# A change to a kernel

A Trainium2 kernel in raw Bass. Each change is traced through the code before it is run; then its result is given, and at the end why.

## The inputs

From the reference program:

~~~python
D_MODEL = 1024
BATCH = 1
SEQ = 256
DEPTH = 1
SB_HEADS = 8
SB_HEAD_DIM = 64
SB_WIDTH = SB_HEADS * SB_HEAD_DIM
SB_BLOCK = 128
POOL_WINDOWS = (2, 4, 8, 16)
POOL_GROUPS = 4
POOL_GROUP_DIM = 64
POOL_WIDTH = POOL_GROUPS * POOL_GROUP_DIM
GM_GROUPS = 4
GM_GROUP_DIM = 64
GM_WIDTH = GM_GROUPS * GM_GROUP_DIM
GM_CHUNK = 128
N_BRANCH = 3
D_FF = 4 * D_MODEL
RMS_EPS = 1e-6
IN_SIZES = (SB_WIDTH, SB_WIDTH, SB_WIDTH, POOL_WIDTH, GM_WIDTH, GM_WIDTH, N_BRANCH * D_MODEL)
D_IN = sum(IN_SIZES)
IN_SPLITS = tuple(int(s) for s in np.cumsum(IN_SIZES)[:-1])
DEPTH_2 = 2
N_MIXERS = 2
N_CONV_LAYERS = (DEPTH_2 + 1) // 2
N_ATTN_LAYERS = DEPTH_2 // 2
N_HEADS = 16
HEAD_DIM = D_MODEL // N_HEADS
MOBA_BLOCK = 256
MOBA_TOP_K = 3
Q_CHUNK = 64
CONV_WIDTH = 31
D_FF_2 = 4 * D_MODEL
N_MOD = 6
EPS = 1e-6
_drawn_inputs = setup_inputs
def setup_inputs(seed=0):
    out = dict(first_inputs(seed))
    for name, value in second_inputs(seed + 1).items():
        if name != "x":
            out[name + "_2"] = value
    return out
def setup_inputs(seed=0):
    import zlib
    import numpy as np
    out = dict(_drawn_inputs(seed))
    spreads = {}
    factors = {'gm_gain': 4.664,
     'b_spatial': 3.01,
     'mix_norm_g_2': 3.805,
     'conv_b_in_2': 8.0,
     'conv_dw_b_2': 8.0,
     'conv_ln_g_2': 4.692,
     'conv_ln_b_2': 8.0,
     'conv_b_out_2': 8.0,
     'attn_q_norm_g_2': 8.0,
     'attn_k_norm_g_2': 8.0}
    for name, (base, spread) in spreads.items():
        noise = np.random.default_rng([zlib.crc32(name.encode()), seed]).standard_normal(out[name].shape)
        drawn = base * np.exp(spread * noise) if base else spread * noise
        out[name] = __import__('jax').numpy.asarray(drawn.astype(out[name].dtype))
    for name, factor in factors.items():
        out[name] = (out[name] * factor).astype(out[name].dtype)
    return out
~~~

## The kernel

This version passes the check below. Parts that the changes do not touch are left out, as marked.

~~~python
from contextlib import ExitStack
import numpy as np
import concourse.bass as bass
from concourse import mybir
ALU = mybir.AluOpType
ACT = mybir.ActivationFunctionType
AX = mybir.AxisListType
F32 = mybir.dt.float32
F32R = mybir.dt.float32r
I32 = mybir.dt.int32
P = 128
SEQ = 256
# ... lines 13 to 73 left out
def build_kernel(nc, x, w_in, w_pool, pool_scale, gm_gain, w_spatial, b_spatial, w_br_sb, w_br_pool,
# ... lines 75 to 80 left out
    with ctx:
# ... lines 82 to 96 left out
        hi = place("hi", [P, RING, UNIT], F32R)
        lo = place("lo", [P, RING, UNIT], F32R)
        X = place("X", [P, TT, D])
        hTh = place("hTh", [P, KT, SEQ], F32R)
        hTl = place("hTl", [P, KT, SEQ], F32R)
        hid_area = area("hid", 16384)
        cst = place("cst", [P, C_END])
        pcol = place("pcol", [P, N_PCOL])
        modT = place("modT", [P, 96])
        cond = place("cond", [P, 16])
        stat = place("stat", [P, 352])
        zero_r = place("zero_r", [P, P], F32R)
        qk_gain = place("qk_gain", [P, 2])
        ada_area = area("ada", 16384)
        row_area = area("rows", 12288)
        acc_area = area("acc", 2048)
        big = area("big", 33600)
        assert size[0] <= nc.sbuf_usable_end
# ... lines 115 to 121 stand in the diff
        row_c = row_area("row_c", 8192, [P, D])
        diag_n = big("diag_n", 0, [P, TT, P])
# ... lines 124 to 129 stand in the diff
        prow = big("prow", 16384, [P, 2, P])
        dwrow = big("dwrow", 24576, [P, 2, P])
        wsrow = big("wsrow", 18432, [P, 4, P])
        gate = big("gate", 0, [P, 6, TT, 512])
        qT = big("qT", 24576, [P, 4, SEQ])
        kT = big("kT", 28672, [P, 4, SEQ])
        gv_sq = big("gv_sq", 16384, [P, SEQ])
        gm_row = big("gm_row", 20480, [P, SEQ])
        vS = ada_area("vS", 0, [P, TT, 512])
        sbt = ada_area("sbt", 4096, [P, 2, 3, 384])
        gt = ada_area("gt", 4096, [P, 3, 512])
        gv = ada_area("gv", 13312, [P, TT, SEQ])
        wpd = big("wpd", 21504, [P, 2, P])
        wsT = row_area("wsT", 0, [P, 4, P])
        pp = row_area("pp", 2048, [P, 2, 16 + SEQ])
        pa = row_area("pa", 4224, [P, 2, 16 + SEQ])
        pb = row_area("pb", 6400, [P, 2, 16 + SEQ])
        gu = row_area("gu", 8576, [P, 2, SEQ])
        bsp = row_area("bsp", 10624, [P, 2, P])
        inv = big("inv", 22528, [P, 2, SEQ])
        u_pad = big("u_pad", 0, [P, 2, 2, U_COLS])
        taps4 = big("taps4", 4608, [P, 3, 2, STRIPS, REP_COLS])
        cmean = big("cmean", 32064, [P, SEQ])
# ... lines 153 to 157 left out
        cshift = acc_area("cshift", 0, [P, SEQ])
        crstd = acc_area("crstd", 1024, [P, SEQ])
        dw_sel = ada_area("dw_sel", 0, [P, 2, TAP_GROUPS, 2 * STRIPS, CH])
        Qs = big("Qs", 0, [P, TT, D])
        Ks = big("Ks", 8192, [P, TT, D])
        Vs = big("Vs", 16384, [P, TT, D])
        aS = hid_area("aS", 0, [P, 4, 2, 384])
        aT = big("aT", 24576, [P, 2, 2, 384])
        qT2 = ada_area("qT2", 0, [P, KT, SEQ])
        kT2 = ada_area("kT2", 8192, [P, KT, SEQ])
        ps = ctx.enter_context(nc.psum_tensor("ps", [P, 8, 512], F32))
# ... lines 169 to 186 left out
        ada_step = sem("ada_step")
        ada_cols = sem("ada_cols")
        ada_kept = sem("ada_kept")
# ... lines 190 to 310 left out
        def slot_of(u, j):
            return (u if j is None else j) % RING
        def load(sp, n, src, j=None):
# ... lines 314 to 320 left out
        def unit_w(pe, u, j, act_h, act_l, k0, bank, first, nk=4, half=None):
# ... lines 322 to 325 left out
            for k4 in range(0, nk, 4):
                if k4 and half is not None:
                    pe.wait_ge(*half)
                for ct in range(UNIT // nk // P):
                    o = ps[:, bank + ct // 2, (ct % 2) * SEQ:(ct % 2 + 1) * SEQ]
                    c = slice(ct * P, (ct + 1) * P)
                    for k in range(k4, k4 + 4):
                        mm(pe, o, wh[:, k, c], act_h[:, k0 + k], first and k == 0 and ct % 2 == 0)
# ... lines 334 to 338 left out
        def unit_x(pe, u, j, act_h, act_l, k0, outs, first, nk=4, cols=512, final=False, need=None):
# ... lines 340 to 344 left out
            for tt in range(TT):
                t = slice(tt * P, (tt + 1) * P)
                for c in range(parts):
                    o = outs(tt, c)
                    n = slice(c * cols, (c + 1) * cols)
                    for k in range(nk):
                        if need is not None and tt == 0 and c == 0:
                            pe.wait_ge(hT_lo, need + k0 + k + 1)
                        mm(pe, o, act_h[:, k0 + k, t], wh[:, k, n], first and k == 0)
# ... lines 354 to 358 left out
        def transposes(pe, src, ready, diag=None):
            for k in range(KT):
                if k % 4 == 0:
                    pe.wait_ge(*ready[k // 4])
                for tt in range(TT):
                    o = tr_bank(k)[:, tt * P:(tt + 1) * P]
                    if diag is None:
# ... lines 366 to 372 left out
        def hT_act(act, fill, b, scale, bias, mod=None):
            if mod is None:
# ... lines 375 to 390 left out
        def hT_dve(dve, fill, b, scale, bias, mod=None):
            if mod is None:
                for k in range(KT):
                    if k % 2 == 0:
                        dve.wait_ge(hT_hi, 8 * b + k + 2)
                    if scale is None:
# ... lines 397 to 415 left out
        def link(dve, ins):
            links["dve"] += 1
            ins.then_inc(dve_chain, 1)
            dve.wait_ge(dve_chain, links["dve"])
        def link_act(act, ins):
            links["act"] += 1
            ins.then_inc(act_chain, 1)
            act.wait_ge(act_chain, links["act"])
        def link_pool(pool, ins):
            links["pool"] += 1
            ins.then_inc(pool_chain, 1)
            pool.wait_ge(pool_chain, links["pool"])
        def rsqrt(dve, y, ss, v, a, n, ss2=None):
            if ss2 is None:
# ... lines 430 to 439 left out
            for _ in range(3):
# ... lines 441 to 480 left out
        def norm_act(act, norm, fill, b, free, scale, bias, mod=None, before=None):
# ... lines 482 to 486 left out
            elif norm > 2:
# ... lines 488 to 505 left out
            if before is not None:
# ... lines 507 to 527 left out
        def stay_warm(n, bank=7):
            for _ in range(n):
# ... lines 530 to 540 left out
        def y_ready(eng, which, last, tt, c):
            if c == 0:
                eng.wait_ge(used, last)
            elif tt == 0:
# ... lines 545 to 564 left out
                    if tt:
                        rstd_fast(dve, POST_ROOT[which], 1, 1, 1)
                    else:
                        rstd(dve, 1, tt)
                    nc.vector.scalar_tensor_tensor(out=X[:, tt], in0=(y_tmp, sqr)[tt][:],
                                                   scalar=rstd_col(1, tt), in1=X[:, tt], op0=ALU.mult,
                                                   op1=ALU.add).then_inc(x_ver, 1)
        def gated_dve(dve, which, last, row, norm=True):
            for tt, c in QUARTERS:
                y_ready(dve, which, last, tt, c)
                y, x = y_half(tt, c), halves(X, tt)[c]
                link(dve, nc.vector.tensor_tensor(y, y_bank(tt, c), row[:, 512 * c:512 * c + 512], ALU.mult))
                ins = nc.vector.tensor_tensor(x, x, y, ALU.add)
                if c == 0:
                    ins.then_inc(x_half, 1)
                    dve.wait_ge(x_half, 2 * (which - 2) + tt + 1)
                    continue
                ins.then_inc(x_ver, 1)
# ... lines 583 to 589 stand in the diff
                                        modT[:, m:m + 1].broadcast_to([P, P]), ident,
                                        start=True, stop=True)
            last.then_inc(row_bc, 1)
        def keep_row(act, layer, i):
            act.wait_ge(row_bc, 2 * layer + i + 1)
            nc.scalar.activation((row_a, row_b)[i][:], pair(6).rearrange("p b n -> p (b n)"),
                                 ACT.Copy).then_inc(row_kept, 1)
        def hid(t, c):
            return t[:, 4 * (c % 2):4 * (c % 2) + 4]
        def mlp_pe(pe, m):
            u0 = U_MLP[m]
            pe.wait_ge(hT_lo, 8 * (2, 5, 8)[m] + 4)
            unit_w(pe, u0, None, hTh, hTl, 0, 4, True)
            pe.wait_ge(hT_lo, 8 * (2, 5, 8)[m] + 8)
            unit_w(pe, u0 + 1, None, hTh, hTl, 4, 4, False)
# ... lines 605 to 615 stand in the diff
                    unit_x(pe, u + h, j + h, hid(hidh, par_), hid(hidl, par_), 0,
                           lambda tt, c, h=h: y_bank(tt, h), False, final=final and h == 1)
                    if after[h] is not None:
                        after[h]()
            with nc.tensor.Fori(0, 3, 1) as i:
# ... lines 621 to 636 stand in the diff
            def relu_of(chunk):
                nc.scalar.activation(relu[:], ps[:, 4:6].rearrange("p b n -> p (b n)"),
                                     ACT.Relu).then_inc(relu_done, 1)
            def hi_of(par_, chunk):
                act.wait_ge(sq_done, chunk + 1)
                nc.scalar.activation(hid(hidh, par_).rearrange("p k n -> p (k n)"), sqr[:],
                                     ACT.Copy).then_inc(hid_hi, 1)
            act_step(act, u0)
            act.wait_ge(used, u0 + 2)
            relu_of(8 * m)
            act_step(act, u0 + 1)
            hi_of(0, 8 * m)
            def body(u, s, js, chunk):
                for j in js:
                    if j % 4 == 1 and j < len(js) - 1:
                        act.wait_ge(used, u + (j + 1))
                        relu_of(chunk + j // 4)
                    act_step(act, u + j, j=s + j)
                    if j % 4 == 1 and j < len(js) - 1:
                        hi_of(1 - j // 4, chunk + j // 4)
            with nc.scalar.Fori(0, 3, 1) as i:
                body(8 * i + (u0 + 2), u0 + 2, range(8), 2 * i + (8 * m + 1))
            body(u0 + 26, u0 + 26, range(4) if m < 2 else range(3), 8 * m + 7)
            if m:
                keep_row(act, m - 1, 1)
        def mlp_pool(pool, m):
            def square(chunk, free):
                pool.wait_ge(relu_done, chunk + 1)
                if free:
                    pool.wait_ge(hid_lo, chunk)
                nc.gpsimd.tensor_tensor(sqr[:], relu[:], relu[:], ALU.mult).then_inc(sq_done, 1)
# ... lines 668 to 710 stand in the diff
        def mlp_dve(dve, m):
            u0 = U_MLP[m]
            def lo_of(par_, chunk):
                dve.wait_ge(hid_hi, chunk + 1)
                nc.vector.tensor_tensor(hid(hidl, par_).rearrange("p k n -> p (k n)"), sqr[:],
                                        hid(hidh, par_).rearrange("p k n -> p (k n)").bitcast(F32),
                                        ALU.subtract).then_inc(hid_lo, 1)
            dve_step(dve, u0)
            dve_step(dve, u0 + 1)
            ada_keep(dve, ADA_HEAD[m])
# ... lines 721 to 739 stand in the diff
                if j == 2:
                    ada_keep(dve, ADA_TAIL[m])
        def mlp_sp(sp, m, w1, w2, ada_free):
            u0 = U_MLP[m]
            v1, v2 = rows3(w1), rows3(w2)
            def first(n, j, c, h):
                load(sp, n, v1[:, 4 * h:4 * h + 4, bass.ds(c * 512, 512)], j)
            def second(n, j, c, h):
                load(sp, n, v2[:, bass.ds(c * 4, 4), h * 512:h * 512 + 512], j)
            for h in range(2):
                first(u0 + h, u0 + h, 0, h)
            for h in range(2):
                first(u0 + 2 + h, u0 + 2 + h, 1, h)
            sp.wait_ge(*ada_free)
            for h in range(2):
                ada_load(sp, ADA_HEAD[m], h)
            for h in range(2):
# ... lines 757 to 767 stand in the diff
        ada_bT = par("ada_b", 0, 96)
        qsq = big("qsq", 24576, [P, TT, 512])
        PAIRS = AT_HEADS // 2
        query_tiles = (slice(0, P), slice(P, 384))
        softmax_rows = [(i, c) for c in query_tiles for i in range(2)]
        def s_col(pair_, j, n):
            at = 320 + 16 * (pair_ % 2) + j
            return stat[:, at:at + n]
        def mod_shift(layer, vec, k):
            return modT[:, (layer * 6 + vec) * 8 + k:(layer * 6 + vec) * 8 + k + 1]
        def mod_scale(layer, vec, k):
            return mod_shift(layer, vec + 1, k)
        PAR_SRC = (("g_mix_pre", g_mix_pre), ("g_ff_pre", g_ff_pre), ("mix_g", mix_norm_g_2),
                   ("mlp_g", mlp_norm_g_2), ("conv_b_in", conv_b_in_2), ("conv_dw_b", conv_dw_b_2),
                   ("conv_ln_g", conv_ln_g_2), ("conv_ln_b", conv_ln_b_2), ("pool_scale", pool_scale),
                   ("c", c_2), ("ada_b", ada_b_2))
        N_PAR_DMAS = (len(PAR_SRC) - 1, 2)
        N_MISC_DMAS = 10
# ... lines 786 to 806 left out
        def _(sp):
# ... lines 808 to 811 left out
                sp.dma_start(wsrow[:], w_spatial[0].rearrange("g t p -> t g p")).then_inc(par_in[1], 16)
            def misc_loads():
                sp.dma_start(inv[:], inv_count).then_inc(misc_in, 16)
                sp.dma_start(gm_row[:], row(gm_gain[0])).then_inc(misc_in, 16)
                sp.wait_ge(pad_ok, 1)
                for g in range(4):
                    r = slice(HD * (g % 2), HD * (g % 2) + HD)
                    sp.dma_start(bsp[r, g // 2], b_spatial[0, g].partition_broadcast(HD)).then_inc(misc_in, 16)
                    sp.dma_start(wpd[r, g // 2, r], w_pool[0, g]).then_inc(misc_in, 16)
                for i, g in enumerate((attn_q_norm_g_2, attn_k_norm_g_2)):
                    for half in range(2):
                        sp.dma_start(qk_gain[HD * half:HD * half + HD, i:i + 1],
                                     g.rearrange("a d -> d a")).then_inc(qk_gain_in, 16)
            win = rows3(w_in[0])
            for c in range(4):
                for h in range(2):
                    load(sp, 2 * c + h, win[:, 4 * h:4 * h + 4, 512 * c:512 * c + 512])
                    if c == 0 and h == 0:
# ... lines 830 to 840 stand in the diff
                    n = 2304 + 512 * c
                    load(sp, U_GATE + 2 * c + h, win[:, 4 * h:4 * h + 4, n:n + 512])
            for c in range(2):
                load(sp, U_BR + c, rows3(w_br_sb[0])[:, :, 512 * c:512 * c + 512])
            load(sp, U_BR + 2, rows3(w_br_pool[0]))
            load(sp, U_BR + 3, rows3(w_br_gm[0]))
            def square(first, w):
                for c in range(2):
                    for h in range(2):
                        load(sp, first + 2 * c + h, rows3(w)[:, 4 * h:4 * h + 4, 512 * c:512 * c + 512])
            square(U_OUT, w_out[0])
            sp.wait_ge(z_done, SB_HEADS)
            for q in range(TAP_GROUPS):
                n = min(4, TAPS - 4 * q)
                r = CH * (q % 4)
                sp.dma_start(dwrow[r:r + CH, q // 4, 0:CH * n].rearrange("g (s c) -> g s c", c=CH),
                             conv_dw_2[0, 4 * q:4 * q + n].rearrange("s (g c) -> g s c", c=CH)).then_inc(dw_in, 16)
            mlp_sp(sp, 0, w_ff_in[0], w_ff_out[0], (o_lo, 8))
# ... lines 859 to 868 left out
                    for t in range(4):
                        sp.dma_start(taps4[CH * t:CH * t + CH, c % 3, :, j, :],
                                     u_pad[CH * j:CH * j + CH, c % 2, :, t:t + REP_COLS]).then_inc(
                                         taps_landed[c % 3], 16)
            for c in range(4):
                for h in range(2):
                    cin(c, h)
            spread(0)
            for c in range(2):
                cout(c, 0)
            spread(1)
            for c in range(2):
                cout(c, 1)
            spread(2)
            spread(3)
            mlp_sp(sp, 1, mlp_w1_2[0], mlp_w2_2[0], (conv_pe, CHUNKS))
            for c in range(6):
# ... lines 886 to 893 stand in the diff
                sp.wait_ge(x_ver, 2 * 5 + tt + 1)
                sp.dma_start(out[0, tt * P:(tt + 1) * P, :], X[:, tt]).then_inc(out_sem, 16)
            sp.wait_ge(out_sem, 32)
        @block.tensor
        def _(pe):
            pe.wait_ge(par_in[0], 16 * N_PAR_DMAS[0])
            pe.wait_ge(cst_in, 16)
            nc.tensor.transpose(ps[:, 0, 0:N_MISC], prow[0:N_MISC, 0], ident[0:N_MISC, 0:N_MISC]).then_inc(
                par_tr, 1)
            norm_pe(pe, 0)
            def other_parameters():
                pe.wait_ge(par_in[1], 16 * N_PAR_DMAS[1])
                nc.tensor.transpose(ps[:, 7, 0:96], prow[0:96, 1], ident[0:96, 0:96])
                for g in range(4):
                    last = nc.tensor.transpose(ps[:, 6, g * P:(g + 1) * P], wsrow[:, g], ident)
                last.then_inc(par_tr, 1)
            for c, bank in ((0, 0), (1, 2)):
                if c == 0:
                    pe.wait_ge(hT_lo, 4)
                unit_w(pe, 2 * c, None, hTh, hTl, 0, bank, True)
                if c == 0:
                    pe.wait_ge(hT_lo, 8)
                    other_parameters()
# ... lines 917 to 928 stand in the diff
            def scores(h):
                if h == 0:
                    pe.wait_ge(qkv_kept, 2)
                if h >= 2:
                    pe.wait_ge(arg_done, h - 1)
                r = slice(HD * (h % 2), HD * (h % 2) + HD)
                k = h // 2
                nc.tensor.matmul(ps[:, 4 + h % 2, 0:SEQ], kT[r, k, 0:P], qT[r, k, :], start=True,
                                 stop=False, skip_group_check=True)
                nc.tensor.matmul(ps[:, 4 + h % 2, SEQ:384], kT[r, k, P:SEQ], qT[r, k, P:SEQ],
                                 start=False, stop=False, skip_group_check=True).then_inc(z_done, 1)
            def suffix(h):
                pe.wait_ge(lnot_done, h + 1)
                if h >= 1:
                    pe.wait_ge(arg_done, h)
                t = sbt[:, h % 2, 1]
                mm(pe, ps[:, 6, 0:SEQ], tri, t[:, 0:SEQ], True)
# ... lines 946 to 956 left out
            for s in range(12):
# ... lines 958 to 962 left out
                elif s == 2:
                    pe.wait_ge(gelu_dve, 4)
                elif s % 2 == 0:
# ... lines 966 to 990 left out
            for c in range(2):
                pe.wait_ge(gate_kept, 5 + c)
                unit_x(pe, U_BR + c, None, hidh, hidl, 0, lambda tt, _, c=c: ps[:, 2 * c + tt], True)
# ... lines 994 to 999 left out
            def square(first, b, whole=False, between=lambda: None):
                for c in range(2):
                    if c:
                        between()
                    for h in range(2):
                        if c == 0:
                            pe.wait_ge(hT_lo, 8 * b + (8 if whole else 4 * h + 4))
                        unit_x(pe, first + 2 * c + h, None, hTh, hTl, 4 * h,
                               lambda tt, _, c=c: y_bank(tt, c), h == 0, final=c == 1 and h == 1)
            def square_by_rows(first, b):
                for h in range(2):
                    for c in range(2):
                        unit_x(pe, first + 2 * h + c, None, hTh, hTl, 4 * h,
                               lambda tt, _, c=c: y_bank(tt, c), h == 0, final=c == 1 and h == 1,
# ... lines 1014 to 1023 left out
            def conv_in(c):
                if c >= 2:
                    pe.wait_ge(u_ok, 2 * (c - 1))
                for h in range(2):
                    unit_w(pe, U_CIN + 2 * c + h, None, hTh, hTl, 0, chunk_bank(c) + h, True, nk=8,
                           half=(hT_lo, 32) if c == h == 0 else None)
# ... lines 1030 to 1050 left out
            gate_row(pe, 0, 0)
# ... lines 1052 to 1073 left out
            def qkv(c, between=lambda: None):
                if c >= 2:
                    pe.wait_ge(qk_kept, c - 1)
                for h in range(2):
                    if c == 0:
                        pe.wait_ge(hT_lo, 48 + 4 * h + 4)
                    unit_x(pe, U_QKV + 2 * c + h, None, hTh, hTl, 4 * h,
                           lambda tt, _: ps[:, chunk_bank(c) + tt], h == 0)
                    if h == 0:
                        between()
            def qk_transposes(src, first):
                pe.wait_ge(qk_n, 1 + first // 4)
                for f in range(4):
                    if first + f >= 2:
                        pe.wait_ge(qk_T, first + f - 1)
                    for k in (2 * f, 2 * f + 1):
                        for tt in range(TT):
                            at = (k % 2) * SEQ + tt * P
                            last = nc.tensor.transpose(ps[:, 6 + f % 2, at:at + P],
# ... lines 1093 to 1108 stand in the diff
                if s < PAIRS:
                    if s == 0:
                        pe.wait_ge(qk_T, 8)
                    if s >= 2:
                        pe.wait_ge(s_arg, 2 * (s - 1))
                    for i in range(2):
                        b, r = 4 + 2 * (s % 2) + i, slice(HD * i, HD * i + HD)
                        mm(pe, ps[:, b, 0:P], qT2[r, s, 0:P], kT2[r, s, 0:P], True)
                        mm(pe, ps[:, b, P:384], qT2[r, s, P:SEQ], kT2[r, s, :]).then_inc(s_z, 1)
                if s == 0:
                    pe.wait_ge(qk_kept, 5)
                if s < 2:
                    stay_warm((8, 4)[s], bank=1)
                if 3 <= s < PAIRS + 3:
                    k = s - 3
                    pe.wait_ge(s_p, 2 * k + 2)
                    if k == 0:
                        pe.wait_ge(qk_kept, 6)
# ... lines 1127 to 1146 left out
        @block.scalar
        def _(act):
            for name, src in PAR_SRC:
                at, n = PARAMS[name]
                if at < P:
                    v = src.rearrange("a (k p) -> (a k) p", p=P)
                    act.dma_start(prow[at:at + n, 0], v).then_inc(par_in[0], 16)
            def first_split():
                split_hi(act, 0, 0)
                act.wait_ge(par_ok, 1)
            nc.scalar.preload_act_table_set(LN_EXP)
            norm_act(act, 0, 0, 0, None, lambda k: par("g_mix_pre", k), lambda k: 0.0, before=first_split)
            for n in range(1, RING):
                split_hi(act, n, n)
            nc.scalar.activation(cond[:, 8:16], par("c", 0, 8), ACT.Sigmoid).then_inc(cond_sig, 1)
            act_step(act, 0)
            act_step(act, 1)
            nc.scalar.activation(qT[:].rearrange("p k n -> p (k n)"),
# ... lines 1165 to 1171 stand in the diff
                act.wait_ge(gelu_dve, 2 * i + 1)
                nc.scalar.activation(gt[:, 1], gt[:, 0], ACT.Sigmoid, scale=GELU_2C).then_inc(gelu_act, 1)
            act.wait_ge(pad_ok, 1)
            nc.scalar.activation(pp[:, :, 16:16 + SEQ], ps[:, 0].rearrange("p (k n) -> p k n", k=2),
                                 ACT.Copy).then_inc(p_kept, 1)
            gelu_parts(0, ps[:, 1])
            act_step(act, 8)
            act.wait_ge(gelu_dve, 2)
            gelu_parts(1, ps[:, 2])
            nc.scalar.preload_act_table_set("natural_log_exp_and_others")
            def softplus(h):
                act.wait_ge(z_done, h + 1)
                if h < 2:
                    act.wait_ge(gelu_dve, 4)
                else:
                    act.wait_ge(arg_done, h - 1)
                t = sbt[:, h % 2, 0]
                nc.scalar.activation(t, ps[:, 4 + h % 2, 0:384], ACT.Abs, scale=SCALE).then_inc(abs_done, 1)
# ... lines 1190 to 1233 left out
            def mod_norm(norm, fill, b, free, layer, vec):
                act.wait_ge(mod_ok, norm - 1)
                norm_act(act, norm, fill, b, free, lambda k: mod_scale(layer, vec, k),
                         lambda k: mod_shift(layer, vec, k), mod=norm - 2)
# ... lines 1238 to 1295 left out
            def keep_T(dst, i, first):
                for f in range(4):
                    act.wait_ge(qk_tr, first + f + 1)
# ... lines 1299 to 1326 left out
                    nc.scalar.activation(hTh[:, k], ps[:, k % 2, 0:SEQ], ACT.Copy).then_inc(hT_hi, 1)
            for u in range(U_WO, U_WO + 2):
                act_step(act, u)
            mod_norm(5, 6, 8, U_WO + 4, 1, 3)
            mlp_act(act, 2)
        @block.vector
        def _(dve):
            nc.vector.sem_inc(ada_step, 8)
            nc.vector.sem_inc(ada_kept, 1)
            dve.wait_ge(cst_in, 16)
            norm_dve(dve, 0)
            dve.wait_ge(par_tr, 1)
            nc.vector.tensor_copy(pcol[:, 0:N_MISC], ps[:, 0, 0:N_MISC]).then_inc(par_ok, 1)
            dve.wait_ge(par_ok, 1)
            split_lo(dve, 0, 0)
            hT_dve(dve, 0, 0, lambda k: par("g_mix_pre", k), None)
            for n in range(1, RING):
                split_lo(dve, n, n)
# ... lines 1345 to 1352 stand in the diff
                    link(dve, nc.vector.tensor_copy(pcol[:, 128:224], ps[:, 7, 0:96]))
# ... lines 1354 to 1366 stand in the diff
                nc.vector.tensor_tensor(gt[:, 0], gt[:, 0], x, ALU.mult).then_inc(gelu_dve, 1)
                dve.wait_ge(gelu_act, 2 * i + 2)
                nc.vector.tensor_tensor(dst, gt[:, 1], x, ALU.mult).then_inc(gelu_dve, 1)
            gelu(0, ps[:, 1], gu[:].rearrange("p k n -> p (k n)"))
            dve_step(dve, 8)
            gelu(1, ps[:, 2], gv[:].rearrange("p t n -> p (t n)"))
            def gating_norm():
                dve.wait_ge(gelu_dve, 4)
                dve.wait_ge(misc_in, 16 * N_MISC_DMAS)
                for tt in range(TT):
                    link(dve, nc.vector.scalar_tensor_tensor(out=gv_sq[:], in0=gv[:, tt], scalar=1.0,
                                                             in1=gv[:, tt], op0=ALU.mult, op1=ALU.mult,
                                                             accum_out=stat[:, tt:tt + 1]))
                rsqrt(dve, N_Y, N_SS, N_V, N_A, SEQ)
                for tt in range(TT):
                    link(dve, nc.vector.scalar_tensor_tensor(out=gv[:, tt], in0=gv[:, tt],
                                                             scalar=stat[:, 8 + tt:9 + tt], in1=gm_row[:],
                                                             op0=ALU.mult, op1=ALU.mult))
# ... lines 1385 to 1469 left out
            late_steps(dve, U_OUT + 3, ADA_HEAD[0])
            mlp_dve(dve, 0)
            dve.wait_ge(row_b_in, 16)
            def mod_scales(layer, vec):
                sc = (layer * 6 + vec + 1) * 8
                g = par("mix_g" if vec == 0 else "mlp_g", 8 * layer, 8)
# ... lines 1476 to 1478 left out
            def mod_hT(fill, b, layer, vec, last, chunk=None):
                hT_dve(dve, fill, b, lambda k: mod_scale(layer, vec, k),
                       lambda k: mod_shift(layer, vec, k), mod=fill - 3)
                late_steps(dve, last, chunk)
# ... lines 1483 to 1534 left out
                    dve.wait_ge(cs_xc, KT + k + 1)
                    nc.vector.scalar_tensor_tensor(out=cxc[:, k], in0=cacc[:, k],
                                                   scalar=par("conv_ln_g", k), in1=crstd[:],
                                                   op0=ALU.mult, op1=ALU.mult).then_inc(cs_ln, 1)
                if 1 <= k <= KT:
                    conv_silu(dve, k - 1)
                if k >= 2:
                    conv_lo(dve, k - 2)
            for u in range(U_COUT, U_COUT + 2):
                dve_step(dve, u, turn=u == U_COUT)
            dve.wait_ge(pool_x, 1)
            dve.wait_ge(row_kept, 1)
            mod_scales(0, 3)
            gated_dve(dve, 2, U_COUT + 3, row_a)
            mod_hT(4, 5, 0, 3, U_COUT + 3, ADA_HEAD[1])
            mlp_dve(dve, 1)
            mod_scales(1, 0)
            dve.wait_ge(row_kept, 2)
# ... lines 1553 to 1564 stand in the diff
                                            qsq[:].rearrange("p t (h d) -> p t h d", d=HD), AX.X,
                                            ALU.add).then_inc(qk_ss, 1)
                if c in (1, 3):
                    dve.wait_ge(qk_ss, c + 1)
                    dve.wait_ge(qk_kept, c + 1)
                    at = 32 * (c // 2)
                    cut = [slice(base + at, base + at + 32) for base in (128, 64, 256, 192)]
                    rsqrt(dve, *(stat[:, q] for q in cut), HD)
                    src = (Qs, Ks)[c // 2]
                    for cc in range(2):
                        for tt in range(TT):
                            v = src[:, tt, cc * 512:(cc + 1) * 512].rearrange("p (h d) -> p h d", d=HD)
                            m = 128 + at + 16 * cc + 8 * tt
                            y = stat[:, m:m + 8].unsqueeze(2).broadcast_to([P, 8, HD])
                            link(dve, nc.vector.tensor_tensor(v, v, y, ALU.mult))
                    dve_inc(qk_n)
            for s in range(PAIRS + 5):
                if s < PAIRS:
# ... lines 1583 to 1591 left out
                    for j, c in enumerate(query_tiles):
                        ins = nc.vector.tensor_reduce(s_col(s, 2 * j, 2), aS[:, s % 4, :, c], AX.X, ALU.max)
                        link(dve, ins)
# ... lines 1595 to 1604 left out
                    dve.wait_ge(hT_hi, 56 + k + 1)
                    nc.vector.tensor_tensor(hTl[:, k], ps[:, k % 2, 0:SEQ], hTh[:, k].bitcast(F32),
                                            ALU.subtract).then_inc(hT_lo, 1)
            for u in range(U_WO, U_WO + 2):
                dve_step(dve, u, turn=u == U_WO)
            mod_scales(1, 3)
            dve.wait_ge(row_kept, 3)
            gated_dve(dve, 4, U_WO + 3, row_a)
            mod_hT(6, 8, 1, 3, U_WO + 3, ADA_HEAD[2])
            mlp_dve(dve, 2)
            dve.wait_ge(row_kept, 4)
            gated_dve(dve, 5, U_MLP[2] + 31, row_b, norm=False)
        @block.gpsimd
        def _(pool):
            nc.gpsimd.memset(zero_r[:].bitcast(F32), 0.0)
            nc.gpsimd.memset(pp[:, :, 0:16], 0.0)
            link_pool(pool, nc.gpsimd.memset(wpd[:], 0.0))
# ... lines 1622 to 1628 stand in the diff
                link_pool(pool, nc.gpsimd.tensor_tensor(dst[:, :, at:], src[:, :, at:],
                                                        src[:, :, at - w // 2:16 + SEQ - w // 2], ALU.add))
                r = slice(HD * (g % 2), HD * (g % 2) + HD)
                link_pool(pool, nc.gpsimd.tensor_tensor(pool_mean[r, g // 2], dst[r, g // 2, 16:],
                                                        inv[r, g // 2], ALU.mult))
                src = dst
            nc.gpsimd.tensor_tensor(pp[:, :, 16:], pool_mean[:], pp[:, :, 16:],
                                    ALU.subtract).then_inc(pool_in, 1)
            for c in range(2):
                pool.wait_ge(product_ok, c + 1)
                nc.gpsimd.tensor_tensor(gate[:, c], gate[:, c], gate[:, 2 + c], ALU.add).then_inc(two_merged, 1)
            pool.wait_ge(o_lo, 8)
            pool.dma_start(row_a[:], row(g_mix_post[0])).then_inc(row_a_in, 16)
            pool.dma_start(row_b[:], row(g_ff_post[0])).then_inc(row_b_in, 16)
            pool.dma_start(row_c[:], row(conv_b_out_2[0])).then_inc(row_c_in, 16)
            mlp_pool(pool, 0)
            pool.wait_ge(dw_ok, 1)
            pool.wait_ge(ada_step, 8 + 8 * (ADA_TAIL[0][0] + 1))
# ... lines 1647 to 1692 left out
~~~

## The check

Each version is built for the chip and then run in the instruction-level simulator with its race detector on. The run must end, and the outputs must be finite and agree with the reference within bounds. A version can fail by a data race, a semaphore race, a deadlock, NaN or inf, wrong values, a read of memory that it has not written, or a refusal by the build. The simulator fills memory that was never written with NaN and refuses most reads of bytes that still belong to an earlier tile.

## Change 1, to the kernel above

~~~diff
--- before.py
+++ after.py
@@ -115,7 +115,7 @@
         hidh = hid_area("hidh", 0, [P, 8, SEQ], F32R)
         hidl = hid_area("hidl", 8192, [P, 8, SEQ], F32R)
         ada_raw = ada_area("ada_raw", 0, [P, 2, 4, 512])
-        ada_acc = acc_area("ada_acc", 0, [P, 512])
+        ada_acc = [acc_area("ada_acc0", 0, [P, 512])]
         pool_mean = acc_area("pool_mean", 0, [P, 2, SEQ])
         row_a = row_area("row_a", 0, [P, D])
         row_b = row_area("row_b", 4096, [P, D])
@@ -124,6 +124,7 @@
         junk_act = big("junk_act", 1024, [P, TT, 2, 512])
         junk_dve = big("junk_dve", 9216, [P, 512])
         y_tmp = big("y_tmp", 12288, [P, D])
+        ada_acc += [big("ada_acc1", 12288, [P, 512]), big("ada_acc2", 14336, [P, 512])]
         relu = big("relu", 16384, [P, 4 * SEQ])
         sqr = big("sqr", 20480, [P, 4 * SEQ])
         whole = big("whole", 24576, [P, KT, SEQ])
@@ -583,7 +584,7 @@
             if norm:
                 norm_dve(dve, which + 1)
         def gate_row(pe, layer, i):
-            pe.wait_ge(ada_kept, (10, 18, 18, 24)[2 * layer + i] + 1)
+            pe.wait_ge(ada_kept, (11, 22, 22, 24)[2 * layer + i] + 1)
             for k in range(KT):
                 m = layer * 48 + (2, 5)[i] * 8 + k
                 last = nc.tensor.matmul(ps[:, 6 + k // 4, (k % 4) * P:(k % 4 + 1) * P],
@@ -605,11 +606,14 @@
             for b in range(4):
                 nc.tensor.matmul(ps[:, b, 0:2], zero_r[:], zero_r[:, 0:2], start=True, stop=False,
                                  skip_group_check=True)
-            ada_sum(pe, ADA_HEAD[m][0])
+            ada_sum(pe, ADA_HEAD[m])
             def first(c, u, j, chunk):
                 pe.wait_ge(relu_done, chunk)
                 unit_w(pe, u, j, hTh, hTl, 0, 4, True)
                 unit_w(pe, u + 1, j + 1, hTh, hTl, 4, 4, False)
+            def loop_sum(q, i):
+                if m < 2:
+                    ada_sum(pe, ada_loop(m, i)[q])
             def second(par_, u, j, chunk, after=(None, None), final=False):
                 pe.wait_ge(hid_lo, chunk)
                 for h in range(2):
@@ -621,16 +625,15 @@
                 n, s = 8 * i + (u0 + 2), u0 + 2
                 first(1, n, s, 2 * i + (8 * m + 1))
                 second(0, n + 2, s + 2, 2 * i + (8 * m + 1))
-                if m < 2:
-                    ada_sum(pe, ada_loop(m, i)[0][0])
+                loop_sum(0, i)
                 first(2, n + 4, s + 4, 2 * i + (8 * m + 2))
+                loop_sum(1, i)
                 second(1, n + 6, s + 6, 2 * i + (8 * m + 2))
-                if m < 2:
-                    ada_sum(pe, ada_loop(m, i)[1][0])
+                loop_sum(2, i)
             n = u0 + 26
             first(7, n, n, 8 * m + 7)
             second(0, n + 2, n + 2, 8 * m + 7,
-                   (lambda: ada_sum(pe, ADA_TAIL[m][0]), (lambda: gate_row(pe, m - 1, 1)) if m else None))
+                   (lambda: ada_sum(pe, ADA_TAIL[m]), (lambda: gate_row(pe, m - 1, 1)) if m else None))
             second(1, n + 4, n + 4, 8 * m + 8, final=True)
         def mlp_act(act, m):
             u0 = U_MLP[m]
@@ -668,43 +671,46 @@
             square(8 * m, m > 0)
             with nc.gpsimd.Fori(1, 8, 1) as c:
                 square(c + 8 * m, True)
-        ADA_IN = [(0, 0, 6), (1, 0, 7)]
-        ADA_QKV = [(18 + q, 1, 6 + q) for q in range(4)]
-        ADA_HEAD = ((2, 0, 8), (10, 0, 10), (22, 1, 10))
-        ADA_TAIL = ((9, 0, 9), (17, 0, 11), (23, 1, 11))
+        ADA_HEAD = ((0, 0, 0, 2), (11, 0, 11, 2), (22, 1, 10, 2))
+        ADA_TAIL = ((10, 0, 10, 0), (21, 1, 9, 0), (23, 1, 11, 0))
+        ADA_STEPS = {0: (0, 0), 2: (0, 1), 3: (1, 0), 4: (1, 1), 5: (2, 0), 6: (2, 1)}
+        ADA_LOADS = {1: (0, 0), 2: (0, 1), 4: (1, 0), 6: (1, 1), 7: (2, 0), 8: (2, 1)}
+        ADA_KEEPS = {4: 0, 6: 1, 7: 2}
         def ada_loop(m, i):
-            return [(2 * i + (8 * m + 3 + q), m, 2 * i + q) for q in range(2)]
+            return [(3 * i + (11 * m + 1 + q), m, 3 * i + (1 - m + q), q) for q in range(3)]
         def ada_load(sp, chunk, h):
-            number, layer, c = chunk
+            number, layer, c, _ = chunk
             sp.wait_ge(ada_step, number * 8 + (4 * h + 4))
             src = rows3(ada_w_2[layer])[:, 4 * h:4 * h + 4, bass.ds(c * 512, 512)]
             sp.dma_start(ada_raw[:, h], src).then_inc(ada_landed[h], 16)
-        def ada_sum(pe, number):
+        def ada_sum(pe, chunk):
+            number, acc = chunk[0], ada_acc[chunk[3]]
             pe.wait_ge(ada_step, number * 8 + 16)
             pe.wait_ge(ada_kept, number + 1)
             for q in range(4):
-                last = nc.tensor.matmul(ps[:, 6, q:q + 1], ada_acc[:, q * P:(q + 1) * P],
+                last = nc.tensor.matmul(ps[:, 6, q:q + 1], acc[:, q * P:(q + 1) * P],
                                         ones[:, 0:1], start=True, stop=True)
             last.then_inc(ada_cols, 1)
-        def ada_unit(dve, number, h):
+        def ada_unit(dve, chunk, h):
+            number, acc = chunk[0], ada_acc[chunk[3]]
             dve.wait_ge(ada_landed[h], number * 16 + 16)
             for k in range(4):
                 step = number * 8 + (8 + 4 * h + k)
                 w, s = ada_raw[:, h, k], cond[:, 4 * h + k:4 * h + k + 1]
                 if h == 0 and k == 0:
-                    ins = nc.vector.tensor_scalar(ada_acc[:], w, s, None, ALU.mult)
+                    ins = nc.vector.tensor_scalar(acc[:], w, s, None, ALU.mult)
                 else:
                     dve.wait_ge(ada_step, step)
-                    ins = nc.vector.scalar_tensor_tensor(out=ada_acc[:], in0=w, scalar=s, in1=ada_acc[:],
+                    ins = nc.vector.scalar_tensor_tensor(out=acc[:], in0=w, scalar=s, in1=acc[:],
                                                          op0=ALU.mult, op1=ALU.add)
                 ins.then_inc(ada_step, 1)
         def late_steps(dve, last, chunk):
             for h in range(2):
                 if chunk is not None:
-                    ada_unit(dve, chunk[0], h)
+                    ada_unit(dve, chunk, h)
                 dve_step(dve, last - 1 + h)
         def ada_keep(dve, chunk):
-            number, layer, c = chunk
+            number, layer, c, _ = chunk
             dve.wait_ge(ada_cols, number + 1)
             at = bass.ds(c * 4 + 48 * layer, 4)
             nc.vector.tensor_tensor(modT[:, at], ps[:, 6, 0:4], ada_bT[:, at], ALU.add).then_inc(ada_kept, 1)
@@ -721,19 +727,20 @@
             lo_of(0, 8 * m)
             def body(u, s, js, chunk, ada):
                 for j in js:
-                    if ada is not None and j % 2 == 0:
-                        ada_unit(dve, ada[j // 4][0], j // 2 % 2)
+                    if ada is not None and j in ADA_STEPS:
+                        q, h = ADA_STEPS[j]
+                        ada_unit(dve, ada[q], h)
                     dve_step(dve, u + j, j=s + j)
                     if j % 4 == 1:
                         lo_of(1 - j // 4, chunk + j // 4)
-                    if ada is not None and j in (3, 7):
-                        ada_keep(dve, ada[j // 7])
+                    if ada is not None and j in ADA_KEEPS:
+                        ada_keep(dve, ada[ADA_KEEPS[j]])
             with nc.vector.Fori(0, 3, 1) as i:
                 body(8 * i + (u0 + 2), u0 + 2, range(8), 2 * i + (8 * m + 1),
                      ada_loop(m, i) if m < 2 else None)
             for j in range(4 if m < 2 else 3):
                 if j < 2:
-                    ada_unit(dve, ADA_TAIL[m][0], j)
+                    ada_unit(dve, ADA_TAIL[m], j)
                 dve_step(dve, u0 + 26 + j)
                 if j == 1:
                     lo_of(1, 8 * m + 7)
@@ -757,11 +764,13 @@
                 second(u0 + 4 + h, u0 + 4 + h, 0, h)
             with nc.sync.Fori(0, 3, 1) as i:
                 n, s = 8 * i + (u0 + 6), u0 + 6
-                for j in range(8):
-                    c = 2 * i + (2, 1, 3, 2)[j // 2]
-                    (first, second)[j // 2 % 2](n + j, s + j, c, j % 2)
-                    if m < 2 and j % 2 == 0:
-                        ada_load(sp, ada_loop(m, i)[j // 4], j // 2 % 2)
+                for j in range(9):
+                    if j < 8:
+                        c = 2 * i + (2, 1, 3, 2)[j // 2]
+                        (first, second)[j // 2 % 2](n + j, s + j, c, j % 2)
+                    if m < 2 and j in ADA_LOADS:
+                        q, h = ADA_LOADS[j]
+                        ada_load(sp, ada_loop(m, i)[q], h)
             for h in range(2):
                 second(u0 + 30 + h, u0 + 30 + h, 7, h)
                 ada_load(sp, ADA_TAIL[m], h)
@@ -830,11 +839,7 @@
                         sp.wait_ge(par_in[0], 16 * N_PAR_DMAS[0])
                     if 2 * c + h == 3:
                         parameter_loads()
-                    elif 2 * c + h >= 5:
-                        half = 2 * c + h - 5
-                        ada_load(sp, ADA_IN[half // 2], half % 2)
             load(sp, U_GV, win[:, :, 2048:2304])
-            ada_load(sp, ADA_IN[1], 1)
             misc_loads()
             for c in range(6):
                 for h in range(2):
@@ -886,8 +891,6 @@
                 for h in range(2):
                     load(sp, U_QKV + 2 * c + h,
                          rows3(attn_w_qkv_2[0])[:, 4 * h:4 * h + 4, 512 * c:512 * c + 512])
-                    if 2 <= c:
-                        ada_load(sp, ADA_QKV[c - 2], h)
             square(U_WO, attn_w_o_2[0])
             mlp_sp(sp, 2, mlp_w1_2[1], mlp_w2_2[1], (s_z, AT_HEADS))
             for tt in range(TT):
@@ -917,12 +920,9 @@
                 unit_w(pe, 2 * c + 1, None, hTh, hTl, 4, bank, False)
             for h in range(2):
                 unit_x(pe, U_V + h, None, hTh, hTl, 4 * h, lambda tt, c: ps[:, 4 + tt], h == 0)
-                if h == 0:
-                    ada_sum(pe, 0)
             pe.wait_ge(qkv_kept, 1)
             unit_w(pe, U_PU, None, hTh, hTl, 0, 0, True)
             unit_w(pe, U_PU + 1, None, hTh, hTl, 4, 0, False)
-            ada_sum(pe, 1)
             pe.wait_ge(kT_kept, 1)
             unit_x(pe, U_GV, None, hTh, hTl, 0, lambda tt, c: ps[:, 2, tt * SEQ:(tt + 1) * SEQ],
                    True, nk=8, cols=SEQ)
@@ -1093,16 +1093,13 @@
                                                        src[:, tt, k * P:(k + 1) * P], ident)
                     last.then_inc(qk_tr, 1)
             def first_unit_done():
-                ada_sum(pe, ADA_QKV[0][0])
-                pe.wait_ge(ada_kept, 18 + 2)
                 gate_row(pe, 1, 0)
             qkv(0)
             qkv(1, first_unit_done)
             pe.wait_ge(row_kept, 3)
-            qkv(2, lambda: ada_sum(pe, ADA_QKV[1][0]))
-            qkv(3, lambda: ada_sum(pe, ADA_QKV[2][0]))
-            qkv(4, lambda: ada_sum(pe, ADA_QKV[3][0]))
-            pe.wait_ge(ada_kept, 22 + 1)
+            qkv(2)
+            qkv(3)
+            qkv(4)
             qk_transposes(Qs, 0)
             qkv(5, lambda: qk_transposes(Ks, 4))
             for s in range(PAIRS + 4):
@@ -1165,7 +1162,6 @@
                                  pair(0).rearrange("p b n -> p (b n)"), ACT.Copy).then_inc(qkv_kept, 1)
             for u in range(2, 8):
                 act_step(act, u)
-            act.wait_ge(ada_step, 8 + 8 * 2)
             nc.scalar.activation(vS[:], pair(4), ACT.Copy).then_inc(qkv_kept, 1)
             def gelu_parts(i, x):
                 nc.scalar.activation(gt[:, 0], x, ACT.Square).then_inc(gelu_act, 1)
@@ -1345,8 +1341,6 @@
             dve.wait_ge(cond_sig, 1)
             link(dve, nc.vector.tensor_tensor(cond[:, 0:8], cond[:, 8:16], par("c", 0, 8), ALU.mult))
             for u in range(8):
-                if u in (2, 3, 5, 6):
-                    ada_unit(dve, *((0, 0), (0, 1), (), (1, 0), (1, 1))[u - 2])
                 dve_step(dve, u)
                 if u == 0:
                     dve.wait_ge(par_tr, 2)
@@ -1354,13 +1348,10 @@
                     k4 = keep.unsqueeze(1).broadcast_to([P, 4, P])
                     nc.vector.tensor_tensor(wsT[:], ps[:, 6].rearrange("p (g n) -> p g n", g=4), k4,
                                             ALU.mult).then_inc(par_ok, 1)
-                if u == 4:
-                    ada_keep(dve, ADA_IN[0])
                 if u == 3:
                     dve.wait_ge(used, 4)
                     nc.vector.tensor_copy(kT[:].rearrange("p k n -> p (k n)"),
                                           pair(2).rearrange("p b n -> p (b n)")).then_inc(kT_kept, 1)
-            ada_keep(dve, ADA_IN[1])
             def gelu(i, x, dst):
                 dve.wait_ge(gelu_act, 2 * i + 1)
                 link(dve, nc.vector.tensor_scalar(gt[:, 0], gt[:, 0], GELU_A, 1.0, ALU.mult, ALU.add))
@@ -1553,12 +1544,7 @@
             gated_dve(dve, 3, U_MLP[1] + 31, row_b)
             mod_hT(5, 6, 1, 0, U_MLP[1] + 31)
             for c in range(6):
-                if 1 <= c < 5:
-                    ada_keep(dve, ADA_QKV[c - 1])
                 dve_step(dve, U_QKV + 2 * c, turn=c > 0)
-                if c < 4:
-                    for h in range(2):
-                        ada_unit(dve, ADA_QKV[c][0], h)
                 if c < 4:
                     dve.wait_ge(qk_sq, c + 1)
                     nc.vector.tensor_reduce(stat[:, 64 + 16 * c:80 + 16 * c].rearrange("p (t h) -> p t h", t=TT),
@@ -1622,7 +1608,6 @@
             nc.gpsimd.sem_inc(pad_ok, 1)
             pool.wait_ge(p_kept, 1)
             pool.wait_ge(misc_in, 16 * N_MISC_DMAS)
-            pool.wait_ge(ada_kept, 2 + 1)
             src = pp
             for g, w in enumerate(WINDOWS):
                 dst, at = (pa, pb)[g % 2], w - 1
~~~

### Trace

1. Hunks in order.
- `ada_acc` becomes three buffers: acc area 0, `big` 12288 and `big` 14336, 2048 bytes each.
- `gate_row` constants go from (10,18,18,24) to (11,22,22,24).
- `mlp_pe` takes three column sums per trip (bank 6) through `loop_sum`. Head and tail sums pass whole tuples.
- `ADA_IN` and `ADA_QKV` go. Chunks are renumbered and carry an accumulator index. `ADA_STEPS`, `ADA_LOADS` and `ADA_KEEPS` place the work.
- The SP loop has a ninth slot that holds only an ada load.
- Input and QKV loads, sums, units and keeps are removed, with `act.wait_ge(ada_step, 24)`, `pool.wait_ge(ada_kept, 3)` and PE's waits for `ada_kept` 20 and 23.

2. Numbering. Head 0; m=0 loop `3*i+1+q` gives 1..9; tail 10; head 11; m=1 loop 12..20; tail 21; then 22 and 23. That is 24 chunks in issue order. Layer 0 columns: 0, then 1..9, then 10, then 11. Layer 1: `3*i+(1-1+q)` gives 0..8, then 9, 10, 11. Each column chunk occurs once, and `c*4+48*layer` tops out at 92, width 4, inside modT's 96.

3. Are the gate rows ready? `ada_kept` starts at 1. `gate_row(0,0)` waits 12: chunks 0..10 kept, and it needs layer 0 chunks 4 and 5. `gate_row(0,1)` waits 23: 0..21 kept, and it needs 10 and 11 (number 11 is the second head). `gate_row(1,0)` waits 23 and needs numbers 16 and 17. `gate_row(1,1)` waits 25, all kept. None exceeds what is kept by then: the tail keep at DVE `j == 2` supplies 23, and its sum precedes `gate_row` on PE.

4. Modulation reads. `mod_scales(0,0)` follows mlp 0 and needs chunks 2 and 3. `mod_scales(0,3)` needs 8 and 9, kept in the m=0 loop. Layer 1 norms need 0..3 and 6..9, kept by the m=1 tail. All precede their use.

5. Raw buffer reuse. `ada_load` waits `number*8+4*h+4`. From the initial 8, the previous chunk's h=0 half brings the count to 8·number+4, and its h=1 half to 8·number+8. Exact. The first load (chunk 0) waits 4 and 8, already met, but `sp.wait_ge(*ada_free)` with `(o_lo, 8)` precedes it, so the attention data in that area is protected as for the old head. Pool waits 8+8·11 = 96, all of chunks 0..10, before dw_sel.

6. Loop order, the main suspicion: can `ada_sum` on PE block the load it needs? DVE body at trip i: j=0 q0h0, j=2 q0h1, j=3 q1h0, j=4 q1h1 then keep q0, j=5 q2h0, j=6 q2h1 then keep q1, j=7 keep q2. SP issues these after ring loads 1, 2, 4, 6, 7 and slot 8. PE takes sum q0 after body units 2,3, q1 after units 4,5, q2 after units 6,7. SP's load j is unit u0+6+8i+j, four beyond body unit j. Slots reused over a trip of eight need RING to divide 8. RING 8 would put `hi` and `lo` at 131072 bytes, and the listed areas alone (24576+16384+16384+12288+2048+33600) bring that to 236352, beyond 224 KiB. RING is therefore taken as 4.

7. What frees the target of load j? The body of `load` and of the steps is left out. If a load waited for PE to finish body unit j, then q1h1 (after load 6) would need unit 6, which follows `loop_sum(1, i)`, which needs q1h1: a cycle. If loads land in a staging buffer freed by the split of the unit four earlier, load 6 needs only DVE step 2. Visible evidence: SP loads u0..u0+3 before `sp.wait_ge(*ada_free)` with `(conv_pe, CHUNKS)` and `(s_z, AT_HEADS)`. Those waits would be redundant if unit u0+3 already needed the last output-projection unit to be used, and they carry weight only when loads run ahead of PE. The dwrow wait on `z_done` fits this too. Staging is the better reading, though not printed.

8. Under staging, by hand. Trip 0, m=0: DVE j=0 needs load slot 1, freed by an earlier step. j=2 needs slot 2. PE uses units 0..3 with splits already made and `hid_lo` 1, then `loop_sum(0)` needs `ada_step` 24, reached at j=2, and `ada_kept` 2, from the head keep. j=3 needs slot 4, after step 0. j=4 needs slot 6, after step 2, and ada_step for chunk 2 h=1 is 24, reached. Keep q0 waits `ada_cols` 2, given by `loop_sum(0)`. `loop_sum(1)` needs 32 (j=4) and kept 3. Units 6,7 follow. j=5 and j=6 need slots 7 and 8, whose ada waits are 28 and 32, reached at j=3 and j=4. Keep q1 at j=6, keep q2 at j=7 after `loop_sum(2)`, which needs 40 and kept 4. No cycle.

9. Middle and last trips. At i=1 chunk 4 h=0 loads after slot 1 and waits 36, reached at j=5 of trip 0. At i=2 the last chunk is 9, `ada_step` ends at 88, and tail chunk 10 waits 84 and 88. At m=1 the loop begins at 12 and ends at 20, with the same offsets. For m=2 slot 8 does nothing.

10. Accumulator overwrites. The first `tensor_scalar` has no wait. Accumulator 0 is rewritten next trip, after keep q0, where DVE waits `ada_cols` past PE's read. Accumulator 1 likewise. Accumulator 2 goes from head to chunk 3 after the head keep, then trip by trip after j=7. The tail uses 0, whose last keep is done.

11. Alias with `y_tmp` (`big` 12288..16384). relu begins at 16384, junk_dve ends at 11264 and junk_act at 9216, so only y_tmp overlaps during an MLP. The head write to 14336 comes in `late_steps`, after DVE's own reads of y_tmp in the X update. After an MLP, y_tmp is rewritten only after `used` reaches the last unit, and PE's read of accumulator 2 precedes that unit. gate, taps4 and Ks also cover these bytes, but y_tmp takes them over before the heads.

12. Removed waits. vS no longer follows any ada_raw read, since the first load is behind `o_lo`. pool_mean shares accumulator 0, whose first write now falls inside mlp 0's loop, later than before. qT2/kT2 follow `gate_row(1,0)`'s wait for 23, so the last ada_raw read is over. Bank 6 has no ada sum in QKV, so PE's removed waits guard nothing; `row_kept` 3 still stands before qkv(2).

13. Legality. The new accumulators are FP32 SBUF, 512 columns, used exactly as the old one. No space is added.

14. Weighing. Counts, columns, accumulators and banks close. The riskiest new access is `loop_sum(1, i)` before units 6,7 while its second half loads after slot 6. It closes only if ring loads are freed by splits, which the `ada_free` waits suggest; otherwise it would be a deadlock. The forecast is a pass, with deadlock as the remaining risk.

Verdict before the run: it passes the check (chance of passing: 80 in 100).

### Result

The version passed the check. It also gave the right result on a Trainium2 chip.

## Why change 1 passed

A near version failed with a data race:

~~~text
PsumBankConflict: PSUM bank conflict (core 0): PE WRITE(ps) and the earlier DVE READ(ps) both use PSUM bank 6, partitions 0-31, and nothing orders them: the earlier instruction is DVE instruction #600 and engine PE is only synchronized with DVE instructions through #596.
Prior Instruction I-7901 : DVE TensorTensor wait:S[ada_cols]>=22 out=[dt.float32@modT_57_set+84:[[96, 128], [1, 4]]] in=[dt.float32@ps_set+3072:[[4096, 128], [1, 4]], dt.float32@pcol_56_set+212:[[512, 128], [1, 4]]] op=AluOpType.add  update:S[ada_kept]++1
[cut]
~~~

From that version to this one:

~~~diff
--- before.py
+++ after.py
@@ -585,5 +585,5 @@
                 norm_dve(dve, which + 1)
         def gate_row(pe, layer, i):
-            pe.wait_ge(ada_kept, (11, 12, 22, 24)[2 * layer + i] + 1)
+            pe.wait_ge(ada_kept, (11, 22, 22, 24)[2 * layer + i] + 1)
             for k in range(KT):
                 m = layer * 48 + (2, 5)[i] * 8 + k
~~~

The riskiest place is PSUM bank 6 during `mlp_pe` for m=1. PE forms the tail column sum of chunk 21 in `ps[:, 6, q:q + 1]`. DVE then reads `ps[:, 6, 0:4]` in `ada_keep`, after `ada_cols` reaches 22. On PE one more `unit_x`, which writes other banks, and then `gate_row(pe, 0, 1)` follow the sum; the matmuls of `gate_row` write banks 6 and 7.

Its data need only chunks 10 and 11, so a wait for 13 would serve the values. The bank needs more: chunk 21's keep must be done. `ada_kept` starts at 1, so that keep raises it to 23, exactly the `22 + 1` in this version. The sum's own wait, `number + 1` = 22, covers keeps only through chunk 20.

The near version had 12 there, a wait for 13 that was already met. Its message names the DVE read with `wait:S[ada_cols]>=22`, output at `modT` +84 (9·4+48) and `ps` +3072 (bank 6): chunk 21's keep. The PE instruction is not printed; it is likely the first bank 6 matmul of this `gate_row`.

The deciding rule, from the message and the Trainium skill's PSUM page, is that two engines' accesses to one bank and quadrant must be ordered, reads included. The skill says a chip raises an error when two engines access one bank and quadrant at the same time; the near version on a chip is not run.

The trace in hindsight. The forecast was right, but its reasons cover the deciding line only in part. Step 3 counted correctly that `gate_row(0,1)` waits for 23 and that the tail keep supplies it, yet it treated the wait as readiness of chunks 10 and 11. It never asked whether DVE had finished reading bank 6, though step 14 says the "banks close". Step 10 is false in "The first `tensor_scalar` has no wait": `dve.wait_ge(ada_landed[h], number * 16 + 16)` stands before it; what it lacks is an `ada_step` wait. Steps 6 and 7 rested on left-out lines: `RING` and what frees a ring load were inferred. The pass settles that the loop does not deadlock, but does not prove the staging reading.

To carry over. When column sums are renumbered or moved and their PSUM bank is shared with another matmul block, check that the block waits for the latest reader of that bank, not only for the chunks whose values it uses.
